# A change to a kernel

A Trainium2 kernel in raw Bass. Each change is traced through the code before it is run; then its result is given, and at the end why.

## The inputs

From the reference program:

~~~python
D_MODEL = 1024
BATCH = 1
SEQ = 1024
DEPTH = 2
DEC_BATCH = 8
DEC_SEQ = 16
PAST_LEN = 512
CHUNK = 64
N_MIXERS = 2
N_HGRN_LAYERS = (DEPTH + 1) // 2
N_GLA_LAYERS = DEPTH // 2
HGRN_EXPAND = 128
HGRN_HEADS = D_MODEL // HGRN_EXPAND
HGRN_DK = HGRN_EXPAND
HGRN_DV = D_MODEL // HGRN_HEADS
HGRN_FDIM = HGRN_HEADS * HGRN_DK
GLA_HEADS = 4
GLA_KEY_DIM = D_MODEL // 2
GLA_VAL_DIM = D_MODEL
GLA_DK = GLA_KEY_DIM // GLA_HEADS
GLA_DV = GLA_VAL_DIM // GLA_HEADS
GLA_GATE_RANK = 16
GLA_GATE_NORMALIZER = 16.0
D_FF = 2816
CONV_WIDTH = 3
ALPHA = (2.0 * DEPTH) ** 0.25
BETA = (8.0 * DEPTH) ** -0.25
LN_EPS = 1e-5
RMS_EPS = 1e-6
kernel_name = "hgrn2_gla_convffn_streaming_step"
~~~

The reference program's inputs, by name, type and shape:

~~~text
x_prompt: float32 [1, 1024, 1024]
x_sample: float32 [8, 16, 1024]
state_hgrn: float32 [1, 8, 8, 128, 128]
state_gla: float32 [1, 8, 4, 128, 256]
state_ffn_conv: float32 [2, 8, 2, 2816]
lb_param: float32 [3, 1024]
hgrn_w_in: float32 [1, 1024, 4096]
hgrn_w_out: float32 [1, 1024, 1024]
hgrn_norm_g: float32 [1, 128]
gla_w_in: float32 [1, 1024, 3088]
gla_w_gk2: float32 [1, 16, 512]
gla_b_gk2: float32 [1, 512]
gla_w_out: float32 [1, 1024, 1024]
gla_norm_g: float32 [1, 256]
ln_mix_g: float32 [2, 1024]
ln_mix_b: float32 [2, 1024]
ffn_w_up: float32 [2, 1024, 5632]
ffn_conv_w: float32 [2, 3, 2816]
ffn_conv_b: float32 [2, 2816]
ffn_w_down: float32 [2, 2816, 1024]
ln_ffn_g: float32 [2, 1024]
ln_ffn_b: float32 [2, 1024]
~~~

## The kernel

This version passes the check below. Parts that the changes do not touch are left out, as marked.

~~~python
import concourse.bass as bass
from concourse import mybir
from contextlib import ExitStack
P = 128
D = 1024
KD = D // P
PROMPT, STREAMS, STREAM_T = 1024, 8, 16
T = PROMPT + STREAMS * STREAM_T
NT = T // P
PT = PROMPT // P
CH = 384
NC = T // CH
TPC = CH // P
# ... lines 14 to 19 stand in the diff
ALPHA = 4.0 ** 0.25
LN_EPS, RMS_EPS = 1e-5, 1e-6
LEVELS = [64, 32, 16, 8, 4, 2, 1]
NL = len(LEVELS)
DEC_FROM = LEVELS.index(STREAM_T // 2)
UNIT = 1024
ROWS = 2 * STREAMS + 4
TAILS = 2 + 2 * STREAMS
# ... lines 28 to 30 left out
U_H = 0
U_WH = U_H + 4 * HEADS_H
U_F0 = U_WH + 8
U_R = U_F0 + 6 * GROUPS
U_G = U_R + 1
U_WG = U_G + 6 * HEADS_G
U_F1 = U_WG + 8
class Signal:
    def __init__(self, sem, per, base=0):
        self.sem, self.per, self.base = sem, per, base
    def at(self, i, k):
        return i * self.per + (self.base + k)
    def layer(self, n, passes):
        return Signal(self.sem, self.per, n * self.per * passes)
def build(nc, A, out):
# ... lines 46 to 48 left out
    with ExitStack() as ctx:
# ... lines 50 to 66 left out
        eps_rms = place("eps_rms", [P, 1], F32)
# ... lines 68 to 71 left out
        xt_hi = place("xt_hi", [P, KD, T], F32R)
        xt_lo = place("xt_lo", [P, KD, T], F32R)
        tm = place("tm", [P, NT, D], F32)
        ring_hi, ring_lo, ring_raw = [], [], []
# ... lines 76 to 81 left out
        att = {}
# ... lines 83 to 120 left out
        rt = tm[0:RANK, :, D - P:D]
# ... lines 122 to 139 left out
        bank = [ctx.enter_context(nc.psum_tensor(f"bank{i}", [P, 512], F32)) for i in range(8)]
        x2_dram = nc.dram_tensor("x2_scratch", (T, D), F32, kind="Internal").ap()
        def sem(name):
            return ctx.enter_context(nc.semaphore(name))
        const_in = sem("const_in")
        x_in = [sem(f"x_in{t}") for t in range(NT)]
        slot_in = [sem(f"slot_in{s}") for s in range(6)]
# ... lines 147 to 155 left out
        ln_std = sem("ln_std")
# ... lines 157 to 163 stand in the diff
        lnrow_in = sem("lnrow_in")
        prep = sem("prep")
# ... lines 166 to 181 stand in the diff
                        g=("z_proj", "z_abs", "z_min", "z_exp", "z_log", "scan_in", "k_ready"))
# ... lines 183 to 186 left out
        SIG = {"h": {k: Signal(sem(f"att_{k}"), v) for k, v in attention_signals("h", DV_H).items()}, "g": {}}
# ... lines 188 to 190 left out
        def ffn_signals():
            s = dict(a_pe=3, a_out=3, conv=3, gelu=1, b_pe=3, mult=3, h_hi=1, h_lo=1, prev=1, tail=2)
            sig = {k: Signal(sem(f"f_{k}"), v) for k, v in s.items()}
            sig["down"] = Signal(sem("f_down"), 2 * NT)
# ... lines 195 to 202 stand in the diff
        tails_dma = sem("tails_dma")
        def blocks(tile, m, n_tokens):
# ... lines 205 to 223 stand in the diff
        WR = 3 * D
# ... lines 225 to 253 left out
        def _(sp):
# ... lines 255 to 258 left out
            for r in range(3):
                sp.dma_start(att["h"]["lb"][:, :, r], A["lb_param"][r].rearrange("(h p) -> p h", p=P)).then_inc(const_in, 16)
            for t in range(NT):
                src = A["x_prompt"][0, t * P:(t + 1) * P, :] if t < PT else A["x_sample"].rearrange("b s d -> (b s) d")
# ... lines 263 to 275 stand in the diff
                        sp.wait_ge(S["vg_pe"].sem, S["vg_pe"].at(i - 1, S["vg_pe"].per))
                    for part, col in ((0, K["vc"]), (1, K["gc"])):
# ... lines 278 to 282 left out
                        sp.wait_ge(S["z_proj"].sem, S["z_proj"].at(i - 1, 3))
                    sp.dma_start(tile["wgk"][:, :], A["gla_w_gk2"][0][:, bass.ds(i * P, P)]).then_inc(S["wgk_in"].sem, 16)
# ... lines 285 to 294 left out
                sp.wait_ge(S["s0new"].sem, S["s0new"].at(i, STREAMS))
                sp.dma_start(K["stream_out"][:, bass.ds(i, 1), :, :].rearrange("b o k v -> k (b o) v"),
                             tile["s0"][:, :, :]).then_inc(S["stream_out"].sem, 16)
            def out_unit(w, u):
                half, kp = u // 4, u % 4
                sp.dma_start(ring_raw[u % 6][:, :].rearrange("p (k n) -> p k n", k=2),
# ... lines 301 to 307 stand in the diff
                    out_unit(w, u)
# ... lines 309 to 321 left out
            def up_units(layer, j, waits):
                F = {k: v.layer(layer, NFF) for k, v in FSIG.items()}
                for u in range(2):
                    for part, done in ((0, "a_pe"), (1, "b_pe")):
                        if waits:
                            sp.wait_ge(F[done].sem, (j * 2 + (u - 2)) * 3 + (F[done].base + 3))
                        sp.dma_start(ring_raw[2 * u + part][:, :].rearrange("p (k n) -> p k n", k=KD),
                                     A["ffn_w_up"][layer][:, bass.ds(j * (2 * P) + (part * FF + u * P), P)]
# ... lines 330 to 337 stand in the diff
            def lnrows(layer, kind, dst):
                for j, name in enumerate((f"ln_{kind}_g", f"ln_{kind}_b")):
# ... lines 340 to 368 left out
            sp.wait_ge(SIG["h"]["stream_out"].sem, SIG["h"]["stream_out"].at(HEADS_H, 0))
            ffn(0)
# ... lines 371 to 377 stand in the diff
                sp.dma_start(x2_dram[t * P:(t + 1) * P, :], tm[:, t, :]).then_inc(x2_out, 16)
            sp.dma_start(att["g"]["norm"][:, :], A["gla_norm_g"][0].partition_broadcast(P)).then_inc(const_in, 16)
# ... lines 380 to 401 left out
        def _(pool):
# ... lines 403 to 430 left out
            with pool.Fori(0, HEADS_H) as i:
                head_units(KIND["h"], i)
# ... lines 433 to 439 stand in the diff
            pool.memset(att["g"]["qz"][:, :, :], 0.0).then_inc(start_pool, 1)
            with pool.Fori(0, HEADS_G) as i:
# ... lines 442 to 445 left out
        def _(pe):
            def mm3(dst, w_hi, w_lo, x_hi, x_lo, start, stop):
                nc.tensor.matmul(dst, w_hi, x_hi, start=start, stop=False)
                nc.tensor.matmul(dst, w_hi, x_lo, start=False, stop=False)
                return nc.tensor.matmul(dst, w_lo, x_hi, start=False, stop=stop)
            def project_feature_major(slot, b0, done, width=P, before=None):
                for c in range(NC):
                    if before:
                        before(c)
                    for k in range(KD):
                        last = mm3(bank[b0 + c][0:width, 0:CH],
                                   ring_hi[slot][:, k * width:(k + 1) * width], ring_lo[slot][:, k * width:(k + 1) * width],
                                   xt_hi[:, k, c * CH:(c + 1) * CH], xt_lo[:, k, c * CH:(c + 1) * CH],
                                   k == 0, k == KD - 1)
                    last.then_inc(done, 1)
            def transpose_tile(t, job):
                for hf in range(2):
                    if job + hf >= 2:
                        pe.wait_ge(tj_lo, job + hf - 1)
                    for k in range(4):
                        kk = 4 * hf + k
# ... lines 467 to 476 stand in the diff
                    pe.wait_ge(unit_split, U + 1)
                    if not first:
# ... lines 479 to 489 stand in the diff
                        for x, t in enumerate(tiles):
                            last = nc.tensor.transpose(bank[b][:, x * P:(x + 1) * P], tile["c0"][:, t * P:(t + 1) * P], ident[:, :])
                        last.then_inc(S["kt_pe"].sem, 1)
                    for t in range(NT):
                        last = nc.tensor.matmul(bank[7][:, t:t + 1], tile["c1"][:, t * P:(t + 1) * P], ones[:, :],
                                                start=True, stop=True)
# ... lines 496 to 503 left out
                        last.then_inc(S["kvp_pe"].sem, 1)
# ... lines 505 to 509 left out
                        last = nc.tensor.matmul(bank[7][:, 0:dv], tile["qz"][:, s, :], tile["s0"][:, s, :],
                                                start=False, stop=(s == STREAMS - 1))
                    last.then_inc(S["odec_pe"].sem, 1)
                    wait("vz", p, 1)
                    for jb, b in zip(range(npj), (3, 4) if n == "h" else (5, 6, 3, 4)):
                        if n == "g":
                            wait("chain", p, (jb + 1) * per_job)
                        last = nc.tensor.matmul(bank[b][:, :], tile["kt"][:, PT, :],
# ... lines 518 to 536 stand in the diff
                    wait("qh", p, 1)
                    wait("o_add", p, 1)
                    if n == "g":
                        wait("s0new", p, STREAMS)
                    for jb in range(npj):
                        if jb >= 2:
                            wait("o_add", p, 1 + (jb - 1) * per_job)
                        for x in range(per_job):
# ... lines 545 to 547 left out
                            if c > 0:
                                last = nc.tensor.matmul(dst, tile["qh"][:, c * P:(c + 1) * P], tile["chain"][:, c - 1, :],
                                                        start=False, stop=True)
# ... lines 551 to 586 stand in the diff
                pe.wait_ge(S["final"].sem, S["final"].at(heads, 0))
# ... lines 588 to 607 left out
                for t in (NT - 2, NT - 1):
                    pe.wait_ge(ln_done, 2 * layer * NT + t + 1)
# ... lines 610 to 622 stand in the diff
                        pe.wait_ge(unit_split, unit + (2 * u + 1))
# ... lines 624 to 631 left out
                        pe.wait_ge(F["mult"].sem, F["mult"].at(f, 0))
# ... lines 633 to 666 left out
                pe.wait_ge(F["mult"].sem, F["mult"].at(NFF - 1, 3))
# ... lines 668 to 698 left out
        def _(act):
            def activate(*a, **k):
                return nc.scalar.activation(*a, **k)
# ... lines 702 to 706 left out
            def ln_rstd(t, n):
                act.wait_ge(ln_moments, n + 1)
                activate(log_var[:, t:t + 1], moments[:, t, 1:2], ACT.Ln, bias=eps_ln[:, :]).then_inc(ln_log, 1)
# ... lines 710 to 718 stand in the diff
                    return slice(c * CH, (c + 1) * CH)
                def token_keys():
                    p = i - 1
                    for jb, (b, t0, t1) in enumerate(((6, 0, 4), (3, 4, 8), (4, 8, 9))):
# ... lines 723 to 772 stand in the diff
                            activate(tile["c0"][:, cols(c)], bank[c][:, 0:CH], ACT.Abs, bias=tile["bcol"][:, :]
                                     ).then_inc(S["z_abs"].sem, 1)
                        wait("z_abs", i, 3)
# ... lines 776 to 825 stand in the diff
                job = job0 + 2 * NT
                for t in range(NT + 2):
                    if t < NT:
                        ln_rstd(t, 2 * layer * NT + t)
                    if t >= 2:
                        act.wait_ge(w_done, (2 * layer + 1) * NT + t - 1)
# ... lines 832 to 838 stand in the diff
                    f = j * 2 + u
                    for c in range(NC):
# ... lines 841 to 899 left out
        def _(dve):
            V = nc.vector
# ... lines 902 to 921 left out
            def attention(K, i, first, last_):
                n, dv = K["n"], K["dv"]
                S, tile = SIG[n], att[n]
                def wait(name, it, k):
                    dve.wait_ge(S[name].sem, S[name].at(it, k))
                def cols(c):
# ... lines 928 to 942 stand in the diff
                        V.tensor_scalar(tile["c1"][:, :], tile["c1"][:, :], tile["span"][:, bass.ds(i, 1), 0],
                                        tile["floor"][:, bass.ds(i, 1), 0], ALU.mult, ALU.add).then_inc(S["forget"].sem, 1)
# ... lines 945 to 947 left out
                        src = tile["c0"]
# ... lines 949 to 951 left out
                            V.tensor_scalar(tile["c1"][:, cols(c)], bank[c][:, 0:CH], tile["bcol"][:, :], 0.0,
                                            ALU.add, ALU.min).then_inc(S["z_min"].sem, 1)
                        wait("z_min", i, 3)
                        wait("z_log", i, 1)
                        V.tensor_tensor(tile["c1"][:, :], tile["c1"][:, :], tile["c0"][:, :], ALU.subtract
                                        ).then_inc(S["scan_in"].sem, 1)
                        wait("scan_in", i, 1)
                        src = tile["c1"]
                    V.tensor_tensor_scan(tile["b"][:, :], keep[:, :], src[:, :], 0.0, ALU.mult, ALU.add).then_inc(S["scanned"].sem, 1)
                    wait("scanned", i, 1)
                    def sub(x):
# ... lines 963 to 977 stand in the diff
                                        ALU.mult).then_inc(S["lvl"].sem, 1)
# ... lines 979 to 1003 stand in the diff
                    decay(x)
                wait("lvl_pe", i, NL - 1)
                wait("pred", i, preds_after(NL - 3))
                V.tensor_tensor(tile["c1"][:, :], tile["q"][:, :], tile["k"][:, :], ALU.mult).then_inc(S["prod"].sem, 1)
                place_scores(NL - 2)
                wait("lvl_pe", i, NL)
# ... lines 1010 to 1021 stand in the diff
                V.tensor_copy(tile["dec"][:, PT:PT + STREAMS],
                              tile["e"][:, PROMPT:T].rearrange("p (s n) -> p s n", n=STREAM_T)[:, :, STREAM_T - 1]
                              ).then_inc(S["dec"].sem, 1)
                wait("qh", i, 1)
                for s in range(STREAMS):
                    last = V.tensor_copy(tile["qz"][:, s, s * STREAM_T:(s + 1) * STREAM_T],
                                         tile["qh"][:, PROMPT + s * STREAM_T:PROMPT + (s + 1) * STREAM_T])
                last.then_inc(S["qz"].sem, 1)
                wait("kh_exp", i, 1)
                V.tensor_tensor(tile["c0"][:, :], tile["c0"][:, :], tile["k"][:, :], ALU.mult).then_inc(S["kh"].sem, 1)
# ... lines 1032 to 1035 left out
                def wait(name, it, k):
                    dve.wait_ge(S[name].sem, S[name].at(it, k))
# ... lines 1038 to 1055 left out
                                       ALU.mult, ALU.add).then_inc(S["o_add"].sem, 1)
# ... lines 1057 to 1062 left out
                                           ALU.mult, ALU.add).then_inc(S["s0new"].sem, 1)
            def add_diagonal(K, p):
# ... lines 1065 to 1067 left out
                for c in range(PT):
                    jb, x = c // per_job, c % per_job
                    if x == 0:
# ... lines 1071 to 1093 stand in the diff
                job = job0 + 2 * NT
                dve.wait_ge(lnrow_in, 32 * (2 * layer + 1))
                for half in range(2):
                    for t in range(NT + (2 if half else 0)):
# ... lines 1098 to 1109 left out
                        if half == 1 and t >= 2:
# ... lines 1111 to 1123 stand in the diff
                dve.wait_ge(params_rd, layer + 1)
# ... lines 1125 to 1154 left out
                        V.tensor_tensor(x, x, bank[3 + c][:, 0:CH], ALU.mult).then_inc(F["mult"].sem, 1)
# ... lines 1156 to 1164 left out
                def group(j, g, down):
# ... lines 1166 to 1172 left out
                    if down:
                        for t in range(NT):
                            if t == 0:
                                dve.wait_ge(AD.sem, AD.at(j - 1, 0))
# ... lines 1177 to 1183 stand in the diff
                    group(j + 1, 0, True)
                dve.wait_ge(AD.sem, AD.at(GROUPS - 1, 0))
# ... lines 1186 to 1246 left out
    level = _np.zeros((P, NL * 64), _np.float32)
# ... lines 1248 to 1270 left out
~~~

## The check

Each version is built for the chip and then run in the instruction-level simulator with its race detector on. The run must end, and the outputs must be finite and agree with the reference within bounds. A version can fail by a data race, a semaphore race, a deadlock, NaN or inf, wrong values, a read of memory that it has not written, or a refusal by the build. The simulator fills memory that was never written with NaN and refuses most reads of bytes that still belong to an earlier tile. The race detector takes semaphore waits and drains, with what follows from them, as order. Queue order serves between TensorE's matmuls and transposes, except in the row-tile case below; on another engine it does not order a compute instruction's write after an earlier compute instruction's read, whatever the distance. It also counts as data races, when nothing orders them, two engines on one PSUM bank and 32-partition quadrant, reads included; two matmuls from different row tiles of one tiling mode into one bank and quadrant; and two Pool instructions in which different Q7 cores both read or both write the same 16 partitions, the cores being counted from each operand's start partition. A wait on an engine's compute instruction covers its earlier compute instructions. Most reads of SBUF or PSUM bytes last written under another tensor's name are refused, padding included.

## Change 1, to the kernel above

~~~diff
--- before.py
+++ after.py
@@ -14,6 +14,7 @@
 FF = 2816
 NFF = FF // P
 GROUPS = NFF // 2
+DOWN_ALL = GROUPS * 2 * NT + 1
 HEADS_H, HEADS_G = 8, 4
 DV_H, DV_G = 128, 256
 RANK = 16
@@ -157,7 +158,6 @@
         ln_step = sem("ln_step")
         ln_a = sem("ln_apply")
         ln_done = sem("ln_done")
-        scaled = sem("scaled")
         res_in = [sem(f"res_in{t}") for t in range(NT)]
         x2_out = sem("x2_out")
         y_out = sem("y_out")
@@ -166,16 +166,14 @@
         start_dve = sem("start_dve")
         start_pool = sem("start_pool")
         def attention_signals(n, dv):
-            tpj = 512 // (2 * dv)
-            nvg = -(-NT // tpj)
             npj = PT * dv // 512
             s = dict(
                 q_proj=3, k_proj=3, z_proj=3, q_sig=3, k_sig=3, q_ready=3, k_ready=1, g_act=1,
                 log_f=1, z_abs=3, z_min=3, z_exp=1, z_log=1, scan_in=1, scanned=1,
-                sub=NL, exp=NL, lvl=NL, lvl_pe=NL, pred=NL + 4, e=1, dec=1, prod=1, qh=1, qz=1, kh_sub=2, kh_exp=1,
+                sub=NL, exp=NL, lvl=NL, lvl_pe=NL, pred=2 * NL + NL - DEC_FROM, e=1, dec=1, prod=1, qh=1, qz=1, kh_sub=2, kh_exp=1,
                 kh=1, kt_pe=3, kt=3, dots_pe=1, dots=1, vz=1, kvp_pe=npj, chain=PT, odec_pe=1,
-                kvd_pe=npj, s0new=STREAMS, o_pe=npj, o_add=NT, squares=NT, lss=1, rstd=1, final=NT,
-                gated=2 if n == "h" else 1, vg_pe=nvg, vg=nvg, forget=2,
+                kvd_pe=npj, s0new=STREAMS, o_pe=npj, o_add=NT, squares=NT, lss=1, rstd=1, gated_o=1, final=1,
+                gated=2 if n == "h" else 1, vg_pe=NT, vg=NT, forget=2,
             )
             s.update(s0_in=16, state_out=16, stream_out=16)
             only = dict(h=("q_sig", "k_sig", "log_f", "forget"),
@@ -195,8 +193,10 @@
             sig["added"] = Signal(sem("f_added"), 2 * NT)
             return sig
         FSIG = ffn_signals()
+        def ffn_sums(layer):
+            return (Signal(FSIG["down"].sem, 2 * NT, layer * DOWN_ALL + 1),
+                    Signal(FSIG["added"].sem, 2 * NT, layer * (DOWN_ALL - 1 + NT) + NT))
         rows_sem = sem("rows_in")
-        params_pe = sem("params_pe")
         params_rd = sem("params_ready")
         tails_pe = sem("tails_pe")
         tails_cp = sem("tails_copied")
@@ -205,19 +205,23 @@
             return tile[:, 0:n_tokens].rearrange("p (g w) -> p g w", w=2 * m)
         def level_tokens(level):
             return T if level >= DEC_FROM else PROMPT
-        def merged(n_vg):
-            order = []
-            for j in range(n_vg):
-                order.append(("vg", j))
-                order += [("level", x) for x in range(j * NL // n_vg, (j + 1) * NL // n_vg)]
-            return order
+        MERGED = [("level", 0), ("vg", 0), ("vg", 1)]
+        for x in range(1, NL):
+            MERGED += [("level", x), ("vg", x + 1)]
+        MERGED += [("vg", t) for t in range(NL + 1, NT)]
+        def vg_dst(dv, t):
+            return bank[6 + t % 2][:, 0:2 * dv]
+        def scores(x, t):
+            if t == PT:
+                return bank[4 + x % 2][:, 0:P]
+            return bank[2 * (x % 2) + t // 4][:, (t % 4) * P:(t % 4 + 1) * P]
         def preds_after(x):
-            return x + 1 + max(0, x - DEC_FROM + 1)
+            return 2 * (x + 1) + max(0, x - DEC_FROM + 1)
         KIND = {
-            "h": dict(n="h", heads=HEADS_H, dv=DV_H, tpj=2, unit0=U_H, units=4, scale=1.0, w=A["hgrn_w_in"][0],
+            "h": dict(n="h", heads=HEADS_H, dv=DV_H, first="k", second="q", unit0=U_H, units=4, scale=1.0, w=A["hgrn_w_in"][0],
                       qc=0, kc=D, vc=2 * D, gc=3 * D, state_in=A["state_hgrn"][0], state_out=out["hgrn_p"][0, 0],
                       stream_out=out["hgrn_s"][0]),
-            "g": dict(n="g", heads=HEADS_G, dv=DV_G, tpj=1, unit0=U_G, units=6, scale=1.0 / 16.0, w=A["gla_w_in"][0],
+            "g": dict(n="g", heads=HEADS_G, dv=DV_G, first="q", second="k", unit0=U_G, units=6, scale=1.0 / 16.0, w=A["gla_w_in"][0],
                       qc=0, kc=D // 2, vc=D, gc=2 * D, state_in=A["state_gla"][0], state_out=out["gla_p"][0, 0],
                       stream_out=out["gla_s"][0]),
         }
@@ -263,13 +267,14 @@
                 sp.dma_start(tm[:, t, :], src).then_inc(x_in[t], 16)
             def attention(K, i, first):
                 S, w, dv, tile = SIG[K["n"]], K["w"], K["dv"], att[K["n"]]
-                for s, col, done, cnt in ((0, K["qc"], "q_proj", 3), (1, K["kc"], "k_proj", 3)):
-                    if not first:
-                        sp.wait_ge(S[done].sem, S[done].at(i - 1, cnt))
-                    elif K["n"] == "g" and s == 0:
-                        sp.wait_ge(S["r_pe"].sem, 3)
+                if not first:
+                    sp.wait_ge(S["q_proj"].sem, S["q_proj"].at(i - 1, 3))
+                    sp.wait_ge(S["k_proj"].sem, S["k_proj"].at(i - 1, 3))
+                elif K["n"] == "g":
+                    sp.wait_ge(S["r_pe"].sem, 3)
+                for s, x in ((0, K["first"]), (1, K["second"])):
                     sp.dma_start(ring_raw[s][:, :].rearrange("p (k n) -> p k n", k=KD),
-                                 w[:, bass.ds(i * P + col, P)].rearrange("(k p) n -> p k n", p=P)).then_inc(slot_in[s], 16)
+                                 w[:, bass.ds(i * P + K[x + "c"], P)].rearrange("(k p) n -> p k n", p=P)).then_inc(slot_in[s], 16)
                 kk = UNIT // (2 * dv)
                 for u in range(KD // kk):
                     if not first and u == 0:
@@ -301,7 +306,8 @@
                              w[kp * 2 * P:(kp + 1) * 2 * P, half * 512:(half + 1) * 512].rearrange("(k p) n -> p k n", p=P)
                              ).then_inc(slot_in[u % 6], 16)
             def out_units_first(S, w, heads):
-                for u, (done, cnt) in enumerate((("q_proj", 3), ("k_proj", 3), ("vg_pe", S["vg_pe"].per))):
+                first, second = ("k_proj", "q_proj") if S is SIG["h"] else ("q_proj", "k_proj")
+                for u, (done, cnt) in enumerate(((first, 3), (second, 3), ("vg_pe", NT))):
                     sp.wait_ge(S[done].sem, S[done].at(heads - 1, cnt))
                     out_unit(w, u)
                 for u in range(3, 6):
@@ -330,8 +336,8 @@
                                      .rearrange("(k p) n -> p k n", p=P)).then_inc(slot_in[2 * u + part], 16)
             def down_units(layer, j, waits):
                 if waits:
-                    dn = FSIG["down"].layer(layer, GROUPS)
-                    sp.wait_ge(dn.sem, dn.at(j - 1, 2 * NT))
+                    dn = ffn_sums(layer)[0]
+                    sp.wait_ge(dn.sem, j * dn.per + dn.base)
                 for u in range(2):
                     sp.dma_start(ring_raw[4 + u][:, :], A["ffn_w_down"][layer][bass.ds(j * (2 * P) + u * P, P), :]
                                  ).then_inc(slot_in[4 + u], 16)
@@ -371,7 +377,7 @@
             sp.wait_ge(FSIG["a_pe"].sem, NFF * 3)
             sp.dma_start(ring_raw[0][:, 0:KD * RANK].rearrange("p (k n) -> p k n", k=KD),
                          A["gla_w_in"][0][:, WR:WR + RANK].rearrange("(k p) n -> p k n", p=P)).then_inc(slot_in[0], 16)
-            sp.wait_ge(FSIG["down"].sem, GROUPS * 2 * NT)
+            sp.wait_ge(FSIG["down"].sem, DOWN_ALL)
             sp.wait_ge(ln_done, 2 * NT)
             sp.wait_ge(tails_dma, 32)
             for t in range(NT):
@@ -433,7 +439,7 @@
             out_units(slot_base["wh"], U_WH)
             ffn_units(slot_base["f0"], U_F0)
             split(U_R, 0, 16 * (slot_base["r"][0] + 1), KD * RANK)
-            pool.wait_ge(FSIG["down"].sem, GROUPS * 2 * NT)
+            pool.wait_ge(FSIG["down"].sem, DOWN_ALL)
             pool.wait_ge(ln_done, 2 * NT)
             pool.wait_ge(tails_dma, 32)
             pool.memset(att["g"]["a"][:, :, :], 0.0)
@@ -467,10 +473,10 @@
                         last = nc.tensor.transpose(bank[4 + hf][:, k * P:(k + 1) * P], tm[:, t, kk * P:(kk + 1) * P], ident[:, :])
                     last.then_inc(tj_done, 1)
             def attention(K, i, first, last_):
-                n, dv, tpj = K["n"], K["dv"], K["tpj"]
+                n, dv = K["n"], K["dv"]
                 S, tile = SIG[n], att[n]
                 U = i * K["units"] + K["unit0"]
-                nvg, npj = S["vg_pe"].per, S["kvp_pe"].per
+                npj = S["kvp_pe"].per
                 def wait(name, it, k):
                     pe.wait_ge(S[name].sem, S[name].at(it, k))
                 if not last_:
@@ -479,11 +485,11 @@
                         wait("pred", i - 1, S["pred"].per)
                     def chunk_ready(c):
                         pe.wait_ge(tj_lo, 2 * TPC * (c + 1))
-                    project_feature_major(0, 0, S["q_proj"].sem, before=(chunk_ready if first and n == "h" else None))
+                    project_feature_major(0, 0, S[K["first"] + "_proj"].sem, before=(chunk_ready if first and n == "h" else None))
                 if not first:
                     p = i - 1
                     wait("kh", p, 1)
-                    wait("vg", p, nvg)
+                    wait("vg", p, NT)
                     if last_:
                         wait("pred", p, S["pred"].per)
                     for jb, (b, tiles) in enumerate(((6, range(0, 4)), (3, range(4, 8)), (4, range(8, 9)))):
@@ -518,19 +524,19 @@
                                                 tile["vz"][:, :, :].rearrange("p s v -> p (s v)")[:, jb * 512:(jb + 1) * 512],
                                                 start=True, stop=True)
                         last.then_inc(S["kvd_pe"].sem, 1)
+                if n == "g" and not last_:
+                    pe.wait_ge(S["wgk_in"].sem, S["wgk_in"].at(i, 16))
+                    pe.wait_ge(S["rt"].sem, 3)
+                    for c in range(NC):
+                        wait("q_ready", i, c + 1)
+                        nc.tensor.matmul(bank[c][:, 0:CH].rearrange("p (t n) -> p t n", n=P), tile["wgk"][:, :],
+                                         rt[:, c * TPC:(c + 1) * TPC, :], start=True, stop=True).then_inc(S["z_proj"].sem, 1)
                 if not last_:
                     pe.wait_ge(unit_split, U + 2)
                     if not first:
                         wait("s0new", i - 1, STREAMS)
                         wait("chain", i - 1, PT)
-                    project_feature_major(1, 3, S["k_proj"].sem)
-                    if n == "g":
-                        pe.wait_ge(S["wgk_in"].sem, S["wgk_in"].at(i, 16))
-                        pe.wait_ge(S["rt"].sem, 3)
-                        for c in range(NC):
-                            wait("q_ready", i, c + 1)
-                            nc.tensor.matmul(bank[c][:, 0:CH].rearrange("p (t n) -> p t n", n=P), tile["wgk"][:, :],
-                                             rt[:, c * TPC:(c + 1) * TPC, :], start=True, stop=True).then_inc(S["z_proj"].sem, 1)
+                    project_feature_major(1, 3, S[K["second"] + "_proj"].sem)
                 if not first:
                     p = i - 1
                     wait("chain", p, PT)
@@ -551,36 +557,32 @@
                         last.then_inc(S["o_pe"].sem, 1)
                 if not last_:
                     kk = UNIT // (2 * dv)
-                    for what, x in merged(nvg):
+                    for what, x in MERGED:
                         if what == "vg":
                             if x == 0:
                                 pe.wait_ge(unit_split, U + K["units"])
-                                if not first:
-                                    wait("o_add", i - 1, NT)
+                            if x < 2 and not first:
+                                wait("o_add", i - 1, NT if x else NT - 512 // dv)
                             if x >= 2:
                                 wait("vg", i, x - 1)
-                            for y, t in enumerate(range(x * tpj, min(NT, (x + 1) * tpj))):
-                                dst = bank[6 + x % 2][:, y * 2 * dv:(y + 1) * 2 * dv]
-                                for k in range(KD):
-                                    s, c = 2 + k // kk, (k % kk) * 2 * dv
-                                    xh, xl = xt_hi[:, k, t * P:(t + 1) * P], xt_lo[:, k, t * P:(t + 1) * P]
-                                    last = mm3(dst, xh, xl, ring_hi[s][:, c:c + 2 * dv], ring_lo[s][:, c:c + 2 * dv],
-                                               k == 0, k == KD - 1)
+                            dst = vg_dst(dv, x)
+                            for k in range(KD):
+                                s, c = 2 + k // kk, (k % kk) * 2 * dv
+                                xh, xl = xt_hi[:, k, x * P:(x + 1) * P], xt_lo[:, k, x * P:(x + 1) * P]
+                                last = mm3(dst, xh, xl, ring_hi[s][:, c:c + 2 * dv], ring_lo[s][:, c:c + 2 * dv],
+                                           k == 0, k == KD - 1)
                             last.then_inc(S["vg_pe"].sem, 1)
                         else:
-                            m, c = LEVELS[x], tile["c0"] if x % 2 == 0 else tile["c1"]
+                            c = tile["c0"] if x % 2 == 0 else tile["c1"]
                             if x == 0:
                                 wait("k_sig" if n == "h" else "k_ready", i, 3 if n == "h" else 1)
                                 wait("q_ready" if n == "h" else "z_min", i, 3)
                             wait("lvl", i, x + 1)
-                            if x >= 3:
-                                wait("pred", i, preds_after(x - 3))
+                            if x >= 2:
+                                wait("pred", i, preds_after(x - 2))
                             for t in range(PT + (1 if x >= DEC_FROM else 0)):
                                 ct = c[:, t * P:(t + 1) * P]
-                                dst = bank[x % 3][:, t * 64:(t + 1) * 64] if t < PT else bank[3 + x % 3][:, 0:64]
-                                last = nc.tensor.matmul(dst.rearrange("p (g w) -> p g w", w=m), ct,
-                                                        ct.rearrange("p (g w) -> p g w", w=2 * m)[:, :, m:2 * m],
-                                                        start=True, stop=True)
+                                last = nc.tensor.matmul(scores(x, t), ct, ct, start=True, stop=True)
                             last.then_inc(S["lvl_pe"].sem, 1)
             def out_projection(layer, unit0, job0):
                 S, heads = (SIG["h"], HEADS_H) if layer == 0 else (SIG["g"], HEADS_G)
@@ -610,13 +612,13 @@
                     transpose_tile(t, job + 2 * t)
             def ffn(layer, unit0, job0, job_next):
                 F = {k: v.layer(layer, NFF) for k, v in FSIG.items()}
-                DN, AD = FSIG["down"].layer(layer, GROUPS), FSIG["added"].layer(layer, GROUPS)
+                DN, AD = ffn_sums(layer)
                 pe.wait_ge(rows_sem, 48 * (layer + 1))
                 pe.wait_ge(w_added, (2 * layer + 2) * NT)
                 for f in range(NFF):
                     last = nc.tensor.transpose(bank[3][:, f * ROWS:(f + 1) * ROWS], rows_in[:, f * P:(f + 1) * P],
                                                ident[0:ROWS, 0:ROWS])
-                last.then_inc(params_pe, 1)
+                last.then_inc(DN.sem, 1)
                 def up(j, unit, first=False):
                     for u in range(2):
                         f = j * 2 + u
@@ -710,9 +712,8 @@
                 act.wait_ge(ln_log, n + 1)
                 activate(inv_std[:, t:t + 1], log_var[:, t:t + 1], ACT.Exp, scale=-0.5).then_inc(ln_std, 1)
             def attention(K, i, first, last_):
-                n, dv, tpj = K["n"], K["dv"], K["tpj"]
+                n, dv = K["n"], K["dv"]
                 S, tile = SIG[n], att[n]
-                nvg = S["vg_pe"].per
                 def wait(name, it, k):
                     act.wait_ge(S[name].sem, S[name].at(it, k))
                 def cols(c):
@@ -723,50 +724,70 @@
                         wait("kt_pe", p, jb + 1)
                         activate(tile["kt"][:, t0:t1, :], bank[b][:, 0:(t1 - t0) * P].rearrange("p (t n) -> p t n", n=P),
                                  ACT.Copy).then_inc(S["kt"].sem, 1)
+                def level(x):
+                    m, c = LEVELS[x], tile["c0"] if x % 2 == 0 else tile["c1"]
+                    v = blocks(c, m, level_tokens(x))
+                    wait("sub", i, x + 1)
+                    activate(v[:, :, 0:m], v[:, :, 0:m], ACT.Exp, scale=-K["scale"])
+                    activate(v[:, :, m:2 * m], v[:, :, m:2 * m], ACT.Exp, scale=K["scale"]).then_inc(S["exp"].sem, 1)
+                def squares():
+                    p = i - 1
+                    for x, t in enumerate([PT] + list(range(PT))):
+                        wait("o_add", p, x + 1)
+                        if x > 0:
+                            wait("squares", p, x)
+                        activate(tile["junk"][:, :], tile["v"][:, t, :], ACT.Square, accum_out=tile["ss"][:, t:t + 1]
+                                 ).then_inc(S["squares"].sem, 1)
+                def rms():
+                    p = i - 1
+                    wait("squares", p, NT)
+                    activate(tile["lss"][:, :], tile["ss"][:, :], ACT.Ln, scale=1.0 / dv, bias=eps_rms[:, :]).then_inc(S["lss"].sem, 1)
+                    wait("lss", p, 1)
+                    activate(tile["rstd"][:, :], tile["lss"][:, :], ACT.Exp, scale=-0.5).then_inc(S["rstd"].sem, 1)
+                def take_vg(t):
+                    wait("vg_pe", i, t + 1)
+                    if t == 0 and not first:
+                        wait("gated_o", i - 1, 1)
+                        wait("squares", i - 1, NT)
+                    src = vg_dst(dv, t)
+                    activate(tile["v"][:, t, :], src[:, 0:dv], ACT.Copy)
+                    activate(tm[:, t, bass.ds(i * dv, dv)], src[:, dv:2 * dv], ACT.Copy).then_inc(S["vg"].sem, 1)
+                if not first:
+                    wait("vg", i - 1, NT)
+                    g = tm[:, :, bass.ds((i - 1) * dv, dv)]
+                    if n == "h":
+                        activate(tile["gt"][:, :, :], g, ACT.Sigmoid).then_inc(S["g_act"].sem, 1)
+                    else:
+                        activate(g, g, ACT.Silu).then_inc(S["g_act"].sem, 1)
                 if n == "h":
                     if not first:
                         token_keys()
                     if not last_:
                         if not first:
                             wait("kvd_pe", i - 1, S["kvd_pe"].per)
-                            wait("vg", i - 1, nvg)
-                        for name, dst, b0 in (("q", tile["c0"], 0), ("k", tile["c1"], 3)):
-                            for c in range(NC):
-                                wait(name + "_proj", i, c + 1)
-                                activate(dst[:, cols(c)], bank[b0 + c][:, 0:CH], ACT.Sigmoid).then_inc(S[name + "_sig"].sem, 1)
-                    if not first:
-                        if last_:
-                            wait("vg", i - 1, nvg)
-                        activate(tile["gt"][:, :, :], tm[:, :, bass.ds((i - 1) * dv, dv)], ACT.Sigmoid).then_inc(S["g_act"].sem, 1)
-                    if not last_:
-                        wait("forget", i, 2)
-                        wait("q_ready", i, 3)
+                        for c in range(NC):
+                            wait("k_proj", i, c + 1)
+                            activate(tile["c1"][:, cols(c)], bank[c][:, 0:CH], ACT.Sigmoid).then_inc(S["k_sig"].sem, 1)
+                        wait("forget", i, 1)
                         activate(tile["c0"][:, :], tile["c1"][:, :], ACT.Ln).then_inc(S["log_f"].sem, 1)
+                        level(0)
+                        for c in range(NC):
+                            wait("q_proj", i, c + 1)
+                            activate(tile["q"][:, cols(c)], bank[3 + c][:, 0:CH], ACT.Sigmoid).then_inc(S["q_sig"].sem, 1)
                 else:
                     if not last_:
                         if not first:
                             wait("qh", i - 1, 1)
-                            wait("vg", i - 1, nvg)
                         for c in range(NC):
                             wait("q_proj", i, c + 1)
                             activate(tile["q"][:, cols(c)], bank[c][:, 0:CH], ACT.Copy, scale=float(P) ** -0.5
                                      ).then_inc(S["q_ready"].sem, 1)
+                        activate(tile["bcol"][:, :], tile["bgk"][:, bass.ds(i, 1)], ACT.Copy).then_inc(S["bcol"].sem, 1)
                     if not first:
                         token_keys()
                     if not last_:
-                        for c in range(NC):
-                            wait("k_proj", i, c + 1)
-                            last = activate(tile["k"][:, cols(c)], bank[3 + c][:, 0:CH], ACT.Copy)
-                        last.then_inc(S["k_ready"].sem, 1)
-                    if not first:
-                        if last_:
-                            wait("vg", i - 1, nvg)
-                        g = tm[:, :, bass.ds((i - 1) * dv, dv)]
-                        activate(g, g, ACT.Silu).then_inc(S["g_act"].sem, 1)
-                    if not last_:
                         if not first:
                             wait("kvd_pe", i - 1, S["kvd_pe"].per)
-                        activate(tile["bcol"][:, :], tile["bgk"][:, bass.ds(i, 1)], ACT.Copy).then_inc(S["bcol"].sem, 1)
                         wait("bcol", i, 1)
                         for c in range(NC):
                             wait("z_proj", i, c + 1)
@@ -776,50 +797,30 @@
                         activate(tile["c0"][:, :], tile["c0"][:, :], ACT.Exp, scale=-1.0).then_inc(S["z_exp"].sem, 1)
                         wait("z_exp", i, 1)
                         activate(tile["c0"][:, :], tile["c0"][:, :], ACT.Ln, bias=ones[:, :]).then_inc(S["z_log"].sem, 1)
-                def level(x):
-                    m, c = LEVELS[x], tile["c0"] if x % 2 == 0 else tile["c1"]
-                    v = blocks(c, m, level_tokens(x))
-                    wait("sub", i, x + 1)
-                    activate(v[:, :, 0:m], v[:, :, 0:m], ACT.Exp, scale=-K["scale"])
-                    activate(v[:, :, m:2 * m], v[:, :, m:2 * m], ACT.Exp, scale=K["scale"]).then_inc(S["exp"].sem, 1)
-                def head_norm():
-                    p = i - 1
-                    for x, t in enumerate([PT] + list(range(PT))):
-                        wait("o_add", p, x + 1)
-                        if x > 0:
-                            wait("squares", p, x)
-                        activate(tile["junk"][:, :], tile["v"][:, t, :], ACT.Square, accum_out=tile["ss"][:, t:t + 1]
-                                 ).then_inc(S["squares"].sem, 1)
-                    wait("squares", p, NT)
-                    activate(tile["lss"][:, :], tile["ss"][:, :], ACT.Ln, scale=1.0 / dv, bias=eps_rms[:, :]).then_inc(S["lss"].sem, 1)
-                    wait("lss", p, 1)
-                    activate(tile["rstd"][:, :], tile["lss"][:, :], ACT.Exp, scale=-0.5).then_inc(S["rstd"].sem, 1)
+                        level(0)
+                        for c in range(NC):
+                            wait("k_proj", i, c + 1)
+                            last = activate(tile["k"][:, cols(c)], bank[3 + c][:, 0:CH], ACT.Copy)
+                        last.then_inc(S["k_ready"].sem, 1)
+                if not first:
+                    squares()
                 if last_:
-                    head_norm()
+                    rms()
                     return
-                order = merged(nvg)
-                order.remove(("level", 0))
-                level(0)
-                if not first:
-                    head_norm()
-                for what, x in order:
-                    if what == "level":
-                        level(x)
-                        continue
-                    wait("vg_pe", i, x + 1)
-                    if x == 0 and not first:
-                        wait("final", i - 1, NT)
-                    t0, t1 = x * tpj, min(NT, (x + 1) * tpj)
-                    src = bank[6 + x % 2][:, 0:(t1 - t0) * 2 * dv].rearrange("p (t n) -> p t n", n=2 * dv)
-                    activate(tile["v"][:, t0:t1, :], src[:, :, 0:dv], ACT.Copy)
-                    activate(tm[:, t0:t1, bass.ds(i * dv, dv)], src[:, :, dv:2 * dv], ACT.Copy).then_inc(S["vg"].sem, 1)
-                wait("scanned", i, 1)
+                for t in range(NL - 1):
+                    level(t + 1)
+                    if t == 0 and not first:
+                        rms()
+                    take_vg(t)
                 if not first:
                     wait("o_add", i - 1, NT)
                     act.wait_ge(S["state_out"].sem, S["state_out"].at(i - 1, 16))
                 activate(tile["e"][:, :], tile["b"][:, :], ACT.Exp, scale=K["scale"]).then_inc(S["e"].sem, 1)
+                take_vg(NL - 1)
                 wait("kh_sub", i, 2)
                 activate(tile["c0"][:, :], tile["c0"][:, :], ACT.Exp, scale=-K["scale"]).then_inc(S["kh_exp"].sem, 1)
+                for t in range(NL, NT):
+                    take_vg(t)
             def out_projection(layer, job0):
                 for t in range(NT):
                     take_transposed(t, job0 + 2 * t)
@@ -832,7 +833,7 @@
                         take_transposed(t - 2, job + 2 * (t - 2))
             def ffn(layer, job_next):
                 F = {k: v.layer(layer, NFF) for k, v in FSIG.items()}
-                DN = FSIG["down"].layer(layer, GROUPS)
+                DN, _ = ffn_sums(layer)
                 def wait(name, f, k):
                     act.wait_ge(F[name].sem, F[name].at(f, k))
                 def tile(j, u, g, first=False):
@@ -928,15 +929,10 @@
                     return slice(c * CH, (c + 1) * CH)
                 if not first:
                     p = i - 1
-                    per_job = 512 // dv
+                    gate(K, p)
                     wait("dots_pe", p, 1)
                     V.tensor_copy(tile["dot"][:, :], bank[7][:, 0:NT]).then_inc(S["dots"].sem, 1)
                     chain_tail(K, p)
-                if not last_ and n == "h":
-                    for c in range(NC):
-                        wait("q_sig", i, c + 1)
-                        V.tensor_tensor(tile["q"][:, cols(c)], bank[c][:, 0:CH], tile["c0"][:, cols(c)], ALU.mult
-                                        ).then_inc(S["q_ready"].sem, 1)
                 if not last_:
                     if n == "h":
                         wait("k_sig", i, 3)
@@ -963,15 +959,19 @@
                         m, c = LEVELS[x], tile["c0"] if x % 2 == 0 else tile["c1"]
                         if x >= 2:
                             wait("lvl_pe", i, x - 1)
-                            wait("pred", i, preds_after(x - 3) if x >= 3 else 0)
+                            if x >= 3:
+                                wait("pred", i, preds_after(x - 3))
                         b = blocks(tile["b"], m, level_tokens(x))
                         V.tensor_tensor(blocks(c, m, level_tokens(x)), b, b[:, :, m - 1:m].to_broadcast([P, b.shape[1], 2 * m]),
                                         ALU.subtract).then_inc(S["sub"].sem, 1)
                     def decay(x):
                         m, c = LEVELS[x], tile["c0"] if x % 2 == 0 else tile["c1"]
                         v = blocks(c, m, level_tokens(x))
-                        if x == 0 and n == "g":
-                            wait("k_ready", i, 1)
+                        if x == 0:
+                            if n == "g":
+                                wait("k_ready", i, 1)
+                            else:
+                                wait("q_ready", i, 3)
                         wait("exp", i, x + 1)
                         V.tensor_tensor(v[:, :, 0:m], v[:, :, 0:m], blocks(tile["k"], m, level_tokens(x))[:, :, 0:m], ALU.mult)
                         V.tensor_tensor(v[:, :, m:2 * m], v[:, :, m:2 * m], blocks(tile["q"], m, level_tokens(x))[:, :, m:2 * m],
@@ -979,25 +979,34 @@
                     def place_scores(x):
                         m = LEVELS[x]
                         mask = level_mask[:, x * 64:(x + 1) * 64].rearrange("p (g w) -> p g w", w=m)
-                        parts = [(0, PT, bank[x % 3][:, :])]
+                        parts = [(0, 4, bank[2 * (x % 2)]), (4, 8, bank[2 * (x % 2) + 1])]
                         if x >= DEC_FROM:
-                            parts.append((PT, NT, bank[3 + x % 3][:, 0:64]))
+                            parts.append((PT, NT, bank[4 + x % 2]))
                         for t0, t1, ps in parts:
                             nt = t1 - t0
                             dst = tile["a"][:, t0:t1, :].rearrange("p t (g w) -> p t g w", w=2 * m)[:, :, :, m:2 * m]
+                            src = ps[:, 0:nt * P].rearrange("p (t g w) -> p t g w", t=nt, w=2 * m)[:, :, :, m:2 * m]
                             msk = mask.unsqueeze(1).to_broadcast([P, nt, 64 // m, m])
-                            V.copy_predicated(dst, msk, ps.rearrange("p (t g w) -> p t g w", t=nt, w=m)).then_inc(S["pred"].sem, 1)
+                            V.copy_predicated(dst, msk, src).then_inc(S["pred"].sem, 1)
                     sub(0)
+                    if n == "h":
+                        for c in range(NC):
+                            wait("q_sig", i, c + 1)
+                            V.tensor_tensor(tile["q"][:, cols(c)], bank[3 + c][:, 0:CH], tile["q"][:, cols(c)], ALU.mult
+                                            ).then_inc(S["q_ready"].sem, 1)
+                    decay(0)
                 if not first:
                     add_diagonal(K, i - 1)
                 if not last_:
-                    decay(0)
                     sub(1)
                 if not first:
-                    gate_and_norm(K, i - 1)
+                    apply_gate(K, i - 1)
+                if not last_:
+                    decay(1)
+                if not first:
+                    apply_rms(K, i - 1)
                 if last_:
                     return
-                decay(1)
                 for x in range(2, NL):
                     sub(x)
                     place_scores(x - 2)
@@ -1010,12 +1019,12 @@
                 wait("pred", i, preds_after(NL - 2))
                 bp = tile["b"][:, 0:PROMPT].rearrange("p (t n) -> p t n", n=P)
                 bs = tile["b"][:, PROMPT:T].rearrange("p (s n) -> p s n", n=STREAM_T)
-                V.tensor_tensor(tile["c0"][:, 0:PROMPT].rearrange("p (t n) -> p t n", n=P), bp,
-                                bp[:, :, P - 1:P].to_broadcast([P, PT, P]), ALU.subtract).then_inc(S["kh_sub"].sem, 1)
                 V.tensor_tensor(tile["c0"][:, PROMPT:T].rearrange("p (s n) -> p s n", n=STREAM_T), bs,
                                 bs[:, :, STREAM_T - 1:STREAM_T].to_broadcast([P, STREAMS, STREAM_T]), ALU.subtract
                                 ).then_inc(S["kh_sub"].sem, 1)
                 place_scores(NL - 1)
+                V.tensor_tensor(tile["c0"][:, 0:PROMPT].rearrange("p (t n) -> p t n", n=P), bp,
+                                bp[:, :, P - 1:P].to_broadcast([P, PT, P]), ALU.subtract).then_inc(S["kh_sub"].sem, 1)
                 wait("e", i, 1)
                 V.tensor_tensor(tile["qh"][:, :], tile["q"][:, :], tile["e"][:, :], ALU.mult).then_inc(S["qh"].sem, 1)
                 V.tensor_copy(tile["dec"][:, 0:PT], tile["e"][:, 0:PROMPT].rearrange("p (t n) -> p t n", n=P)[:, :, P - 1])
@@ -1071,23 +1080,28 @@
                         dve.wait_ge(S["o_pe"].sem, S["o_pe"].at(p, jb + 1))
                     V.scalar_tensor_tensor(tile["v"][:, c, :], tile["v"][:, c, :], tile["dot"][:, c:c + 1],
                                            bank[6 + jb % 2][:, x * dv:(x + 1) * dv], ALU.mult, ALU.add).then_inc(S["o_add"].sem, 1)
-            def gate_and_norm(K, p):
+            def gate(K, p):
                 n, dv = K["n"], K["dv"]
                 S, tile = SIG[n], att[n]
                 g = tm[:, :, bass.ds(p * dv, dv)]
-                def wait(name, k):
-                    dve.wait_ge(S[name].sem, S[name].at(p, k))
-                wait("g_act", 1)
+                dve.wait_ge(S["g_act"].sem, S["g_act"].at(p, 1))
                 if n == "h":
                     V.tensor_tensor(g, g, tile["gt"][:, :, :], ALU.mult).then_inc(S["gated"].sem, 1)
-                    wait("gated", 1)
+                    dve.wait_ge(S["gated"].sem, S["gated"].at(p, 1))
                 V.tensor_tensor(g, g, tile["norm"][:, :].unsqueeze(1).to_broadcast([P, NT, dv]), ALU.mult).then_inc(S["gated"].sem, 1)
-                wait("gated", 2 if n == "h" else 1)
-                wait("rstd", 1)
-                for t in range(NT):
-                    gt = tm[:, t, bass.ds(p * dv, dv)]
-                    V.scalar_tensor_tensor(gt, tile["v"][:, t, :], tile["rstd"][:, t:t + 1], gt, ALU.mult, ALU.mult
-                                           ).then_inc(S["final"].sem, 1)
+            def apply_gate(K, p):
+                dv, S, tile = K["dv"], SIG[K["n"]], att[K["n"]]
+                g = tm[:, :, bass.ds(p * dv, dv)]
+                dve.wait_ge(S["gated"].sem, S["gated"].at(p, S["gated"].per))
+                dve.wait_ge(S["o_add"].sem, S["o_add"].at(p, NT))
+                V.tensor_tensor(g, g, tile["v"][:, :, :], ALU.mult).then_inc(S["gated_o"].sem, 1)
+            def apply_rms(K, p):
+                dv, S, tile = K["dv"], SIG[K["n"]], att[K["n"]]
+                g = tm[:, :, bass.ds(p * dv, dv)]
+                dve.wait_ge(S["gated_o"].sem, S["gated_o"].at(p, 1))
+                dve.wait_ge(S["rstd"].sem, S["rstd"].at(p, 1))
+                V.tensor_tensor(g, g, tile["rstd"][:, :].unsqueeze(2).to_broadcast([P, NT, dv]), ALU.mult
+                                ).then_inc(S["final"].sem, 1)
             def out_projection(layer, job0):
                 for t in range(NT):
                     take_transposed(t, job0 + 2 * t)
@@ -1111,13 +1125,13 @@
                             take_transposed(t - 2, job + 2 * (t - 2))
                             scale_residual(t - 2, layer)
             def scale_residual(t, layer):
-                V.tensor_scalar(tm[:, t, :], tm[:, t, :], ALPHA, None, ALU.mult).then_inc(scaled, 1)
+                V.tensor_scalar(tm[:, t, :], tm[:, t, :], ALPHA, None, ALU.mult).then_inc(FSIG["added"].sem, 1)
             def ffn(layer, job_next):
                 F = {k: v.layer(layer, NFF) for k, v in FSIG.items()}
-                DN, AD = FSIG["down"].layer(layer, GROUPS), FSIG["added"].layer(layer, GROUPS)
+                DN, AD = ffn_sums(layer)
                 def wait(name, f, k):
                     dve.wait_ge(F[name].sem, F[name].at(f, k))
-                dve.wait_ge(params_pe, layer + 1)
+                dve.wait_ge(DN.sem, DN.at(0, 0))
                 V.tensor_copy(params[:, :, :], bank[3][:, 0:NFF * ROWS].rearrange("p (f r) -> p f r", r=ROWS)).then_inc(params_rd, 1)
                 for u in range(2):
                     V.memset(ax[u][:, 0:2], 0.0)
@@ -1177,7 +1191,6 @@
                             add_down(j - 1, t)
                     split(j * 2 + 1, 1, g)
                 group(0, 0, False)
-                dve.wait_ge(scaled, NT * (layer + 1))
                 with dve.Fori(0, GROUPS // 2) as pair:
                     j = pair * 2 + 1
                     group(j, 1, True)
~~~

### Trace

1. Hunks in order.
- `DOWN_ALL = 11*18+1 = 199`; `scaled` and `params_pe` go, their increments move onto `f_added` and `f_down` through `ffn_sums`.
- Signals: `pred` per = 14+7-3 = 18 (`DEC_FROM` = 3), `vg`/`vg_pe` per = 9, `final` = 1, new `gated_o`.
- `MERGED`, `vg_dst` (banks 6/7), `scores` (banks 0-5), new `preds_after`; `first`/`second` swap k and q for "h".
- SP: slot loads, `out_units_first`, `down_units`; SP and Pool wait on `DOWN_ALL`.
- PE: projections swapped, z matmuls earlier, per-tile vg, full 128x128 score matmuls.
- ACT: gate activation first, `level(0)` earlier, `squares`, `rms`, `take_vg`.
- DVE: `gate` first, `q_ready` later, new `place_scores`, prompt `kh_sub` moved, `apply_gate`, `apply_rms`.

2. `f_down`. Per layer: one params increment, then 198. Base 1 for layer 0, 200 for layer 1. `dve.wait_ge(DN.sem, DN.at(0, 0))` asks 1 and 200, the params transposes. `down_units` asks `j*18+base`, equal to the old `at(j-1, 18)` shifted by the base. SP and Pool ask 199, the end of layer 0. The counts agree.

3. `f_added`. `scale_residual` gives 9 per layer under `half == 1 and t >= 2`; bases are 9 and 207+9 = 216. The removed `wait_ge(scaled, ...)` is replaced by `dve.wait_ge(AD.sem, AD.at(j - 1, 0))`, which at j = 1 asks 9, all scalings. Other uses of `AD` on PE (633-666) are left out.

4. `pred`. Levels 0-2 give 2 increments, levels 3-6 give 3: 6+12 = 18. `preds_after`: 2, 4, 6, 9, 12, 15, 18. PE level x writes banks 2(x%2), 2(x%2)+1 and 4+x%2, last read by `place_scores(x-2)`; `wait("pred", i, preds_after(x - 2))` covers it. Level 0 (banks 0,1) waits for `k_sig` 3 or `z_min` 3, the readers of banks 0-2. Level 1 writes bank 3 after `lvl` 2, which follows `decay(0)` and its wait on `q_ready` 3 or `k_ready` 1. Each score slice is written once with start and stop, so cleared bits do no harm. `place_scores(x-2)` relies on `wait("lvl_pe", i, x - 1)` in `sub(x)`, which remains.

5. Banks 6/7. vg 0 asks `o_add` 9-4 = 5 for "h": the decode tile (bank 7), then c = 0..3 in bank 6, closed. For "g" it asks 7: c = 4,5 are the last readers of bank 6. vg 1 asks 9. `wait("vg", i, x - 1)` frees the bank of x-2. `take_vg(0)` overwrites `v` after `gated_o` and `squares` of i-1, its last readers.

6. Cycles, head i ≥ 1. ACT g_act needs `vg(i-1)` 9, its own last `take_vg`. DVE `gate` follows, then `dots_pe`, which needs the kt transposes and `kh`, from DVE's previous trip. `decay(0)` needs `q_ready`, hence `q_proj`, which waits on `s0new` and `chain` from `chain_tail`, earlier on DVE. PE o jobs precede level 0; jobs ≥ 2 for "g" need `o_add` from `add_diagonal`, after `decay(0)`, which needs only `k_proj`. `squares` needs `o_add`, `level(1)` needs `sub(1)`, `rms` precedes `take_vg(0)`, `apply_rms` needs `rstd`. `take_vg(6)` needs vg 6 after PE level 5; `kh_sub` 2 needs level 6, after vg 6, which needs `vg` 5. No printed cycle.

7. `c0`/`c1` reuse on ACT for "h". `k_sig` writes `c1` after `kvd_pe(i-1)`, which follows the kt transposes of `c0` and the dots on `c1`. `log_f` writes `c0` after `forget` 1 only; the second `forget` instruction lies in 945-947, left out, so whether it only reads `c1` is not shown. `q_sig` now writes `tile["q"]`; its last DVE reader is `qh(i-1)`, earlier on DVE than `kh(i-1)`, which PE awaited before the kt transposes: covered.

8. The swapped `kh_sub` order. The stream part writes `c0[:, PROMPT:T]`, then `place_scores(6)`, then the prompt part. `c0` holds level 6, read by PE; `wait("lvl_pe", i, NL)` precedes both. `kh_exp` waits for 2. This closes.

9. `gt` and the gate columns. ACT writes `gt` for head i-1; the previous reader is `gate(i-2)` on DVE, covered by `take_vg(0)`'s wait on `gated_o(i-2)` in trip i-1. `gate` waits on `g_act`; `apply_gate` on `gated` and `o_add` 9; `apply_rms` on `gated_o` and `rstd`. The product order g·norm·v·rstd equals the old one. `rstd` is rewritten by `rms` in trip i+1; its reader `apply_rms(i-1)` precedes `sub(2)` on DVE, which ACT awaits in `level(2)`. `final.at(heads, 0)` equals the base plus heads with per 1.

10. `bcol`. Its write moved above `wait("kvd_pe", i - 1, ...)`. The DVE reader `z_min(i-1)` precedes `qh(i-1)`, which ACT awaits. The ACT reader `z_abs(i-1)` was awaited by `wait("z_abs", i, 3)` in that trip. Both reads are ordered.

11. Removed `wait("scanned", i, 1)` before `e` reads `b`: `level` waits on `sub`, issued after the scan, so it is covered. The write of `e` follows the reads by `qh`/`dec` of i-1 through the same `sub` waits.

12. Slots on SP. Both loads now wait for both projections of i-1. For "g" first, `r_pe` 3 precedes both. In `out_units_first`, slot 0 held k for "h" and waits on `k_proj`; slot 1 waits on `q_proj`. Pool's split order is left out; slot 0 remains unit U+1.

13. z matmuls moved before the k projection: banks 0-2 after `q_ready` c+1, the ACT copy out. `rt` lies in `tm[0:RANK, :, 896:1024]`, the columns of head 3, written by `take_vg` of head 3 after z of head 3 (vg_pe follows z on PE; z is K=16, a row tile only reading SBUF, and `level(0)` came after `z_proj` waits). The z matmuls have 16 rows, the following k projection writes banks 3-5, different banks. Level 0 writes banks 0,1 after `z_min`, which waited on `z_proj`. `z_abs` (ACT) and `z_min` (DVE) share banks as before; the wait that separates them is in 949-951, left out.

14. `squares` reads `v[t]` after `o_add` x+1; `apply_gate` only reads `v`. `decay(0)` writes `c0` after `exp` 1; `sub(0)` writes `c0` after the scan was awaited. `sub(1)` writes `c1`, last read by ACT `log_f` and DVE `forget`; the scan's wait on `log_f` is left out. In "h" the write of `k` (second `forget`) is read by `decay(0)` on the same engine. The old ACT `wait("forget", i, 2)` ordered it through `log_f`; now it asks 1. But `wait("scanned", i, 1)` is a wait on a later DVE instruction, which covers the earlier one, provided it is issued before the scan, as printed. The same wait orders its read of `c1` before `sub(1)`.

15. Operands. `copy_predicated` src is a 4-D PSUM view, one PSUM input; the mask of shape [64/m, m] matches the old columns since the old moving operand was the odd halves. `apply_rms` broadcasts an SBUF operand. No new space.

16. Weighing. No printed line yields a certain fault. The riskiest new access is `log_f` under `forget` 1, closed for `k` by `wait("scanned", i, 1)`, and vg 0 under `NT - 512 // dv`, whose count matches. Residual risk lies in races on omitted lines and in the shared semaphores. The forecast is a pass.

Verdict before the run: it passes the check (chance of passing: 62 in 100).

### Result

The version passed the check.

## Why change 1 passed

A near version failed with a data race:

~~~text
PsumBankConflict: PSUM bank conflict (core 0): Activation READ(bank6) and the earlier PE WRITE(bank6) both use PSUM bank 6, partitions 0-31, and nothing orders them: the earlier instruction is PE instruction #267 and engine Activation is only synchronized with PE instructions through #248.
Prior Instruction I-1322 :  PE Matmult out=[dt.float32@bank6_set+256:[[512, 128], [1, 256]]] in=[dt.float32r@ring_hi3_72_set+512:[[1024, 128], [1, 256]], dt.float32r@xt_hi_60_set+7040:[[9216, 128], [1, 128]]] start_tensor_calc=False stop_tensor_calc=False tile_size=(128, 128) tile_position=(0, 0) 
[cut]
~~~

From that version to this one (the hunks that bear on the fault; 2 others are left out):

~~~diff
--- before.py
+++ after.py
@@ -211,7 +211,5 @@
         MERGED += [("vg", t) for t in range(NL + 1, NT)]
         def vg_dst(dv, t):
-            slots = 2 * 512 // (2 * dv)
-            c = (t % slots) * 2 * dv
-            return bank[6 + c // 512][:, c % 512:c % 512 + 2 * dv]
+            return bank[6 + t % 2][:, 0:2 * dv]
         def scores(x, t):
             if t == PT:
@@ -560,13 +558,12 @@
                 if not last_:
                     kk = UNIT // (2 * dv)
-                    slots = 512 // dv
                     for what, x in MERGED:
                         if what == "vg":
                             if x == 0:
                                 pe.wait_ge(unit_split, U + K["units"])
-                            if x < slots and x % (slots // 2) == 0 and not first:
-                                wait("o_add", i - 1, NT - PT // 2 if x == 0 and n == "h" else NT)
-                            if x >= slots:
-                                wait("vg", i, x - slots + 1)
+                            if x < 2 and not first:
+                                wait("o_add", i - 1, NT if x else NT - 512 // dv)
+                            if x >= 2:
+                                wait("vg", i, x - 1)
                             dst = vg_dst(dv, x)
                             for k in range(KD):
~~~

The weak place is `vg_dst`, since ScalarE now copies each tile after its own `vg_pe` increment. `return bank[6 + t % 2][:, 0:2 * dv]` puts tile x+1 in the other bank while `take_vg(x)` reads, and `wait("vg", i, x - 1)` holds tile x until the copy of tile x-2 has finished.

The near version packed four slots for "h" (`dv` = 128): tile 0 at bank 6 column 0, tile 1 at column 256, with no `vg` wait below x = 4. The message fits. `bank6_set+256` is tile 1; `xt_hi_60_set+7040` = 6·1152+128 is k = 6, token tile 1; `ring_hi3_72_set+512` is slot 2+6//4, column 2·256. #267 − #248 = 19 = 6·3+1, so #248 likely ends tile 0, and the unnamed ScalarE read is likely `take_vg(0)`.

The rule stands in the message and in the Trainium skill, "PSUM — Partial Sum Buffer": two engines on one bank and quadrant collide even at disjoint columns, so guard by bank. The kernel before the change also put two tiles in a bank, but raised `vg_pe` once after both. On the chip: not run.

The trace in hindsight. Step 5 decided it: `o_add` 5 and 7 recount correctly and the `vg` wait frees the bank, though the bank alternation itself was not singled out.

Step 4, "4+x%2, last read by `place_scores(x-2)`": false at x = 3, 4, as levels 1 and 2 read neither bank 5 nor 4; the readers are the second projection's, covered by level 0's wait on `q_ready` 3 or `k_ready` 1. Step 6, "needs only `k_proj`": `decay(0)` also waits on `exp` 1. Step 9, "The product order g·norm·v·rstd equals the old one": false; the old instruction computed (v·rstd)·(g·norm), and the new pair computes ((g·norm)·v)·rstd. The factors are the same, so only the rounding can differ, and the pass shows that it stays within the bounds.

Steps 3, 5 (decode tile first), 7, 13 and 14 (second `forget` writes `k`) rested on left-out lines; the pass settles those doubts for the simulator only.

To carry over. When a change makes PSUM results consumed per tile instead of per bank, list the bank of each consecutive tile and check that TensorE's next write goes to another bank or waits for the reader. Disjoint columns of one bank and quadrant do not separate two engines.
